# A change to a kernel

A Trainium2 kernel in raw Bass. Each change is traced through the code before it is run; then its result is given, and at the end why.

## The inputs

From the reference program:

~~~python
D_MODEL = 1024
BATCH = 1
SEQ = 512
DEPTH = 1
CHUNK = 64
QBLK = 128
A_QBLK = CHUNK
HEAD_DIM = 64
A_HEADS = 8
A_DIM = A_HEADS * HEAD_DIM
IDX_HEADS = 8
IDX_DIM = 64
TOPK_MAX = 256
B_HEADS = 8
B_DIM = B_HEADS * HEAD_DIM
C_HEADS = 4
C_HEAD_DIM = 128
C_DIM = C_HEADS * C_HEAD_DIM
N_MEM = 256
N_BRANCH = 3
D_FF = ((8 * D_MODEL // 3 + 255) // 256) * 256
REL_BUCKETS = 32
REL_MAX_DIST = 128
EPS = 1e-6
SPLIT_SIZES = (A_DIM, A_DIM, A_DIM, IDX_HEADS * IDX_DIM, IDX_DIM, IDX_HEADS,
               B_DIM, B_DIM, B_DIM, C_DIM, N_BRANCH * D_MODEL)
N_IN = sum(SPLIT_SIZES)
DEPTH_2 = 2
N_A = DEPTH_2 // 2
N_B = DEPTH_2 - N_A
PLE_DIM = 256
ROPE_THETA = 10000.0
A_HEADS_2 = 4
A_DQK = 128
A_DV = 256
A_QK = A_HEADS_2 * A_DQK
A_VW = A_HEADS_2 * A_DV
A_CONV = 4
A_CHUNK = 64
A_COLS = 2 * A_QK + 3 * A_VW + 2 * A_HEADS_2
B_KV_HEADS = 4
B_HD = 128
DILATED_GROUPS = ((128, 1), (512, 4), (2048, 16))
B_GROUPS = len(DILATED_GROUPS)
B_QW = B_GROUPS * B_KV_HEADS * B_HD
def setup_inputs(seed=0):
    out = dict(first_inputs(seed))
    for name, value in second_inputs(seed + 1).items():
        if name != "x":
            out[name + "_2"] = value
    return out
def setup_inputs(seed=0):
    import zlib
    import numpy as np
    out = dict(_drawn_inputs(seed))
    spreads = {}
    factors = {'b_gate': 8.0,
     'g_mem': 8.0,
     'g_mix_post': 3.319,
     'g_ffn_pre': 3.147,
     'g_ffn_post': 4.719,
     'hnorm_a_2': 3.598,
     'norm_kv_2': 8.0,
     'knorm_2': 8.0,
     'norm_b_2': 8.0,
     'qnorm_b_2': 8.0,
     'ple_norm_2': 7.307}
    for name, (base, spread) in spreads.items():
        noise = np.random.default_rng([zlib.crc32(name.encode()), seed]).standard_normal(out[name].shape)
        drawn = base * np.exp(spread * noise) if base else spread * noise
        out[name] = __import__('jax').numpy.asarray(drawn.astype(out[name].dtype))
    for name, factor in factors.items():
        out[name] = (out[name] * factor).astype(out[name].dtype)
    return out
~~~

## The kernel

This version passes the check below. Parts that the changes do not touch are left out, as marked.

~~~python
from contextlib import ExitStack
import math
import numpy as np
import concourse.bass as bass
from concourse import mybir
F32 = mybir.dt.float32
F32R = mybir.dt.float32r
ALU = mybir.AluOpType
ACT = mybir.ActivationFunctionType
AX_X = mybir.AxisListType.X
ds = bass.ds
P = 128
S = 512
NT = S // P
D = 1024
KD = D // P
SLAB = 2048
HALF = 512
# ... lines 19 to 29 left out
C_BQ, C_BV, C_CQ, C_GATE = 2120, 3144, 3656, 4168
STAGES = [("mk", 2), ("mv", 2), ("cq", 2), ("ik", 1), ("iq", 2), ("aqk", 4), ("av", 2), ("bqk", 4),
          ("bv", 2), ("gate", 24), ("wout", 4), ("ffn_in", NF), ("ffn_out", NF // 2),
          ("gt2", 1), ("qk2", 4), ("v2", 4), ("o2", 4), ("z2", 4), ("wout2", 4), ("pp0", 1), ("pg0", 4),
          ("kv3", 4), ("q3", 6), ("z3", 2), ("wout3", 2), ("pp1", 1), ("pg1", 4)]
WHOLE = ("wout", "ffn_out", "pp0", "pp1")
SHARES = {"wout": (0, 1), "ffn_out": (0, 1), "pp0": (4, 4), "pp1": (4, 4), "gt2": (0, 1), "o2": (8, 0), "z2": (8, 8), "kv3": (2, 6), "q3": (0, 12), "pg0": (8, 0),
          "pg1": (8, 0), "wout2": (0, 8), "wout3": (0, 8)}
BASE, EV_A, EV_V, COUNT = {}, {}, {}, dict(STAGES)
def _number_stages():
    g = a = v = 0
    for name, n in STAGES:
        BASE[name], EV_A[name], EV_V[name] = g, a, v
        da, dv = SHARES.get(name, (n, n))
# ... lines 44 to 54 left out
NORMS = {n: i for i, n in enumerate(["mem", "x", "post", "ffn", "fpost", "a2", "g0", "kv3", "g1"])}
# ... lines 56 to 60 left out
SEAMS = {"ffnA": "ffn_in", "a2A": "gt2"}
# ... lines 62 to 82 left out
def constants():
# ... lines 84 to 99 left out
    rope = np.stack([np.cos(ang), np.sin(ang)], 1).astype(np.float32)
# ... lines 101 to 106 left out
    return {"c_sq": sq.reshape(P, -1), "c_onehot": onehot, "c_rope": rope, "c_dil": dil}
# ... lines 108 to 112 left out
BESIDE_A = [("bqk", s, 8 * s, 8) for s in range(4)]
SCORE_STEPS = [6, 7, 8, 9, 10, 11, 14, 15, 16, 17, 18, 19]
IK_W = 72
def in_step(beside, step):
    return [(stage, s, b, k) for stage, s, first, steps in beside for b in range(2) for k in range(KD)
            if first + (KD * b + k) * steps // (2 * KD) == step]
def slabs_begun(beside, step):
# ... lines 120 to 125 stand in the diff
    return 2 if j < 6 else 0
def word_of(u):
    return 4 * (u % 4)
def at(base, i, o, unroll=2):
    return base + o + unroll * i, (base + o) % 2, (base + o) // 2 + unroll // 2 * i
def over_slabs(eng, stage, body, first=0, count=None, unroll=2):
# ... lines 132 to 143 left out
def _program(nc, A, ctx):
    SB0 = 16512
    ARENA = 115
    def place(name, kib, words, dtype=F32, parts=P):
        return nc.alloc_sbuf_tensor_at(name, [parts, words], dtype, offset=SB0 + int(kib * 1024))
    def arena(name, kib, words, dtype=F32, parts=P):
        return place(name, ARENA + kib, words, dtype, parts)
    def sem(name):
        return ctx.enter_context(nc.semaphore(name))
# ... lines 153 to 161 left out
    rope = place("rope", 104.5, NT * 128)
    gain_row = place("gain_row", 108.5, D)
# ... lines 164 to 190 left out
    ROW = NT * D
# ... lines 192 to 200 left out
    mkT, mv = arena("mkT", 64, 4 * N_MEM), arena("mv", 68, 2 * HALF)
    iqT, ikT = arena("iqT", 16, 4 * S), arena("ikT", 24, S)
# ... lines 203 to 209 stand in the diff
    sp_raw, sp_hi, sp_lo = arena("sp_raw", 77, PACK), arena("sp_hi", 87, PACK, F32R), arena("sp_lo", 58, PACK, F32R)
    sums_r = place("sums_r", 103.5, 2 * P, F32R)
    aqk_hi, aqk_lo = arena("aqk_hi", 32, 8 * S, F32R), place("aqk_lo", 0, 8 * S, F32R)
# ... lines 213 to 218 left out
    offset = [arena(f"offset{a}", 53 + 2 * a, S) for a in range(2)]
    prob = [arena(f"prob{a}", 82 + 2 * a, S) for a in range(4)]
    probT = [place(f"probT{a}", 99.5 + 2 * a, S) for a in range(2)]
    early_logits, early_up = (place(n, 99.5 + 2 * a, S) for a, n in enumerate(("early_logits", "early_up")))
# ... lines 223 to 232 left out
    o2, z2 = arena("o2", 33, ROW), arena("z2", 49, ROW)
# ... lines 234 to 248 left out
    q3 = [arena(f"q3{g}", 48 + 8 * g, NT * HALF) for g in range(3)]
# ... lines 250 to 256 left out
    k3R = place("k3_residues", 101.5, 4 * S)
# ... lines 258 to 261 left out
    w_own, w_other, w_gap, w_factor = ([arena(f"{n}{x}", 90 + x + 0.125 * i, 32) for x in range(2)] for i, n in enumerate(("own", "other", "gap", "factor")))
    w_joint, w_part, w_share = ([arena(f"{n}{x}", 90.5 + x + 0.0625 * i, 16) for x in range(2)] for i, n in enumerate(("joint", "part", "share")))
    prob3T = [place(f"prob3T{a}", k, S) for a, k in enumerate((80, 82, 86))]
    prob_y = place("prob_y", 84, S)
    y3_hi, y3_lo = place("y3_hi", 64, 4 * S, F32R), place("y3_lo", 72, 4 * S, F32R)
    banks = ctx.enter_context(nc.psum_tensor("banks", [P, 8, 512], F32))
# ... lines 268 to 273 left out
    ld_vec, ld_const, ld_ident, ld_vec0 = sem("ld_vec"), sem("ld_const"), sem("ld_identity"), sem("ld_first_vec")
    first_rows, first_half_hi = sem("first_rows_loaded"), sem("first_halves_hi")
    root_diag_made, root_row, mk_scaled = sem("root_diagonal_made"), sem("root_row_made"), sem("mk_scaled")
# ... lines 277 to 282 stand in the diff
    ev_a, ev_v = sem("emptied_by_scalar"), sem("emptied_by_vector")
    raw_init = sem("raw_init")
    t_done, t_hi, t_lo = sem("transposed"), sem("transposed_hi"), sem("transposed_lo")
# ... lines 286 to 291 left out
    at_log, at_neg, at_exp, at_norm = sem("logits"), sem("logits_negated"), sem("exponents"), sem("probs")
# ... lines 293 to 298 left out
    st_z, st_ln, st_sp, st_r, st_a, st_am, st_pv, st_hi, st_lo = (sem(n) for n in (
        "stick_z", "stick_ln", "stick_sp", "stick_r", "stick_a", "stick_masked", "stick_pv", "stick_hi", "stick_lo"))
# ... lines 301 to 324 left out
    def wait_tile(eng, stage, t, c=0):
        if t < NT - 1:
            eng.wait_ge(tile_done, (NT - 1) * (GROUP_NO[stage] + c) + t + 1)
        else:
            eng.wait_ge(slab_used, BASE[stage] + COUNT[stage] // GROUPS[stage] * (c + 1))
# ... lines 330 to 342 left out
    def stat_at(buf, u, s):
        x, far_unit, h, i = unit_of(u)
        at_ = 4 * (4 * far_unit + i) + 2 * s + h % 2
        return buf[x][:, at_:at_ + 1]
    def share_at(h, far_unit, i):
        at_ = 2 * (4 * far_unit + i) + h % 2
# ... lines 349 to 357 left out
    def _(sp):
        first = slot_of(raw, 0).rearrange("p (k c) -> p k c", k=KD)
        def first_slab(k0, n, loaded):
            sp.dma_start(first[:, k0:k0 + n], A["w_mem_kv"][k0 * P:(k0 + n) * P, 0:256].rearrange("(k p) c -> p k c", p=P)).then_inc(loaded, 16)
        sp.dma_start(sq[:, 0:P], A["c_sq"][:, 0:P]).then_inc(ld_ident, 16)
        first_slab(0, 4, first_rows)
        for t in range(2):
            sp.dma_start(mem_rows[:, t * D:(t + 1) * D], A["mem"][t * P:(t + 1) * P, :]).then_inc(ld_mem[t], 16)
        first_slab(4, 2, slab_in[0])
        first_slab(6, 2, slab_in[0])
        def load(stage, pieces, first=0, count=None, unroll=2):
            def body(i, s, j):
                g, slot, _ = at(BASE[stage], i, s, unroll)
                if BASE[stage] + s >= 2:
                    sp.wait_ge(lo_made, g - 1)
                for dst, src in pieces(slot, s, j):
                    sp.dma_start(dst, src).then_inc(slab_in[slot], 16)
            over_slabs(sp, stage, body, first, count, unroll)
        def columns(w, c0, rows=D, width=256):
# ... lines 377 to 382 left out
        def load_wide(stage, w, order=(0, 1, 2)):
            per = COUNT[stage] // WIDE[stage]
            for s in range(COUNT[stage]):
# ... lines 386 to 388 left out
                sp.wait_ge(lo_made, g - 1)
# ... lines 390 to 401 left out
        for row, v in ((40, A["norm_b_2"]), (48, A["ple_norm_2"][0]), (56, A["ple_norm_2"][1]), (V_BGATE, A["b_gate"])):
            sp.dma_start(vec_rows[row:row + v.shape[0] // P, :], v.rearrange("(k p) -> k p", p=P)).then_inc(ld_vec, 16)
        for t in (0, 2):
            sp.dma_start(R3[:, t:t + 2], A["x"][t * P:(t + 2) * P, :].rearrange("(t p) d -> p t d", p=P)).then_inc(ld_x[t // 2], 16)
            if t == 0:
                load("mv", columns(A["w_mem_kv"], HALF), 0, 1)
        sp.dma_start(sq[:, P:], A["c_sq"][:, P:]).then_inc(ld_const, 16)
        load("mv", columns(A["w_mem_kv"], HALF), 1, 1)
        load("cq", columns(w_in, C_CQ))
        load("ik", index_pieces)
        load("iq", columns(w_in, C_IQ))
        load("aqk", columns(w_in, C_AQ))
# ... lines 414 to 419 stand in the diff
                branch, col0 = s % 3, (2 * i + s // 3) * P
                up = A[("w_up_a", "w_up_b", "w_up_c")[branch]]
                sp.wait_ge(lo_made, g - 1)
                sp.dma_start(slot_of(raw, slot, KD * P).rearrange("p (k c) -> p k c", k=KD),
                             w_in[:, ds(C_GATE + branch * D + col0, P)].rearrange("(k p) c -> p k c", p=P)).then_inc(slab_in[slot], 16)
                sp.dma_start(slot_of(raw, slot, 12 * P)[:, KD * P:].rearrange("p (k c) -> p k c", k=4),
                             up[:, ds(col0, P)].rearrange("(k p) c -> p k c", p=P)).then_inc(slab_in[slot], 16)
        load("wout", full_rows(A["w_out"]))
# ... lines 428 to 431 left out
        load("ffn_out", full_rows(A["w_ffn_out"]))
# ... lines 433 to 436 left out
        load("gt2", gate_pieces)
        load("qk2", columns(A["w_in_a_2"], 0))
        load_wide("v2", A["w_in_a_2"][:, 1024:2048])
        load_wide("o2", A["w_in_a_2"][:, 2048:3072])
        load_wide("z2", A["w_in_a_2"][:, 3072:4096])
# ... lines 442 to 446 left out
        sp.wait_ge(ev_a, EV_A["kv3"] + 2)
        sp.wait_ge(ev_v, EV_V["kv3"] + 6)
        sp.dma_start(v_scratch.ap().rearrange("(t p) f -> p t f", p=P), v3[:].rearrange("p (t f) -> p t f", t=NT)).then_inc(v_out, 16)
        load("z3", columns(A["w_in_b_2"], 3 * HALF))
        sp.wait_ge(v_out, 16)
        sp.wait_ge(rp_T, 12)
        sp.dma_start(v3R[:], v_scratch.ap().rearrange("(j c) f -> j (c f)", c=4)).then_inc(v_in, 16)
        load_wide("wout3", A["w_out_b_2"])
        def statistics(x):
            sp.wait_ge(dl_exp, 16 * (x + 1))
            sp.dma_start(near_scratch[x].ap().rearrange("(t p) w -> p t w", p=P), w_own[x][:, 0:16].rearrange("p (t w) -> p t w", t=NT)).then_inc(st_out, 16)
            sp.dma_start(far_scratch[x].ap().rearrange("(j c) w -> j (c w)", c=4), w_own[x][:, 16:32]).then_inc(st_out, 16)
            sp.wait_ge(st_out, 32 * (x + 1))
            sp.dma_start(w_other[x][:, 0:16].rearrange("p (t w) -> p t w", t=NT), far_scratch[x].ap().rearrange("(t p) w -> p t w", p=P)).then_inc(st_in, 16)
            sp.dma_start(w_other[x][:, 16:32], near_scratch[x].ap().rearrange("(j c) w -> j (c w)", c=4)).then_inc(st_in, 16)
# ... lines 462 to 465 left out
        for c in range(2):
            for t in range(NT):
                sp.wait_ge(r_cols, 8 + 4 * c + t + 1)
                sp.dma_start(A["out"][t * P:(t + 1) * P, HALF * c:HALF * (c + 1)], R3[:, t, HALF * c:HALF * (c + 1)]).then_inc(out_done, 16)
        sp.wait_ge(out_done, 128)
    @block.gpsimd
    def _(pool):
        pool.memset(half_neg[:], -0.5).then_inc(raw_init, 1)
        def split_lo(g0, g1):
            def one(g, slot):
                pool.wait_ge(hi_made, g + 1)
                pool.tensor_tensor(slot_of(w_lo, slot), slot_of(raw, slot), slot_of(w_hi, slot).bitcast(F32),
                                   ALU.subtract).then_inc(lo_made, 1)
# ... lines 479 to 634 left out
    def _(pe):
        def mm(out, lhsT, rhs, start, stop, **kw):
            return pe.matmul(out, lhsT, rhs, start=start, stop=stop, **kw)
# ... lines 638 to 641 left out
        def transposes(name, rows, tiles, tok_tiles=NT, first=0, first_tile=0):
# ... lines 643 to 663 left out
        def wait_slab(stage, i, s, j, unroll=2, whole=True):
# ... lines 665 to 673 left out
        def transposed_ahead(name, rows, tok_tiles=NT, begun=False):
# ... lines 675 to 689 left out
        def in_quarters(stage, s, ready=None):
# ... lines 691 to 699 left out
        def gemm_T(stage, x_hi, x_lo, kt=KD, tok=S, first=0, count=None, after=None, whole=True):
# ... lines 701 to 712 left out
        def gemm_wide(stage, c, x_hi, x_lo, half, kt=KD, ready=None, bank_free=None, between=None, after_tile=None):
            per = kt // 4
            for s in range(per):
# ... lines 716 to 720 left out
                for t in range(NT):
                    if s == 0 and bank_free is not None:
                        bank_free(t)
                    for k in range(4 * s, 4 * s + 4):
                        if t == 0 and ready is not None:
                            ready(k)
                        at_ = slice(k * S + t * P, k * S + (t + 1) * P)
# ... lines 728 to 736 left out
        def gemm_rows(stage, x_hi, x_lo, kt=KD, tok=S, width=256, first=0, count=None, after=None, between=None, whole=True, begun=0):
            def body(i, s, j, ready=None):
# ... lines 739 to 741 left out
                tiles = tok // P
                order = [(t, k) for t in range(tiles) for k in range(kt)] if tok == S else [(t, k) for k in range(kt) for t in range(tiles)]
                for t, k in order[begun:]:
# ... lines 745 to 747 left out
                    at_ = slice(k * tok + t * P, k * tok + (t + 1) * P)
# ... lines 749 to 820 left out
        U_C, U_A, U_D = 0, 16, 48
        for step in range(16 + LAG_OUT):
# ... lines 823 to 846 left out
            for j, pair, t in score_pairs(step):
# ... lines 848 to 851 left out
                for b in range(2):
                    rows = slice(64 * b, 64 * b + 64)
# ... lines 854 to 861 left out
        def pair_logits(n):
            pe.wait_ge(at_neg, U_A + n)
            passes = ((aqk_hi, aqk_hi), (aqk_hi, aqk_lo), (aqk_lo, aqk_hi))
            for no, (queries, keys) in enumerate(passes):
                for m in (n, n + 1):
                    h, t = head_and_tile(m)
                    rows = slice(64 * (m % 2), 64 * (m % 2) + 64)
# ... lines 869 to 871 left out
                    if no == 2:
                        ins.then_inc(at_log, 1)
        def pair_outputs(n):
            pe.wait_ge(at_trc, U_A + n + 2)
            if n == 0:
                pe.wait_ge(ev_a, EV_A["bqk"])
                pe.wait_ge(ev_v, EV_V["bqk"])
# ... lines 879 to 893 left out
        for step in range(32 + LAG_OUT):
# ... lines 895 to 917 left out
        def gate_slab(i, s):
            slot = wait_slab("gate", i, s, s + 6 * i, 6)
            gate_logits(slot, 2 * slot, 0, KD)
            gate_up(slot, 2 * slot + 1, s, 0, 4).then_inc(slab_used, 1)
        EARLY = BASE["gate"] % 2
        def early_products(first, stop):
            for n in range(first, stop):
# ... lines 925 to 931 left out
                else:
                    if n == KD:
                        pe.wait_ge(early_out, 1)
                    ins = gate_up(EARLY, 1, 0, n - KD, n - KD + 1)
                    if n == KD + 3:
                        ins.then_inc(slab_used, 1)
# ... lines 938 to 947 stand in the diff
                off = (kt - jt) * P
                ins = mm(stick_tiles(h)[jt][:, off:], sums_r[:, 0:P] if jt == kt else sums_r[:, P:2 * P],
                         part[:, TILE_AT[kt]:TILE_AT[kt] + TILE_N[kt]], False, part is sp_lo and kt == NT - 1, skip_group_check=True)
            return ins
        def stick_pair(p):
# ... lines 953 to 955 left out
            for kt in range(NT):
                for b in range(2):
                    h = 2 * p + b
                    ins = mm(banks[64 * b:64 * b + 64, 0, kt * P:], bv[:, kt * HALF + h * 64:kt * HALF + (h + 1) * 64],
                             stick_a[h % 4][:, TILE_AT[kt]:TILE_AT[kt] + TILE_N[kt]], kt == 0, kt == NT - 1, skip_group_check=True)
            ins.then_inc(st_pv, 1)
        def first_stick_z():
            pe.wait_ge(at_lo, 8)
            pe.wait_ge(ev_a, EV_A["bv"] + 1)
# ... lines 965 to 971 left out
        for step in range(1, 8 + 2):
# ... lines 973 to 978 left out
            if step == 3:
                pe.wait_ge(ev_a, EV_A["gate"])
# ... lines 981 to 1008 left out
        gate_up(1 - EARLY, 0, 1, 0, 4).then_inc(slab_used, 1)
        pe.wait_ge(lo_made, BASE["gate"] + 3)
        gate_logits(EARLY, 2 * EARLY, 0, KD)
        gate_up(EARLY, 2 * EARLY + 1, 2, 0, 4).then_inc(slab_used, 1)
# ... lines 1013 to 1017 left out
        def gemm_whole(stage, x_hi, x_lo, ready=None, ahead_of_last=None):
# ... lines 1019 to 1024 left out
            for s, products in turns:
# ... lines 1026 to 1028 left out
                for q, t in products:
# ... lines 1030 to 1038 left out
                    at_ = slice(k * S + t * P, k * S + (t + 1) * P)
# ... lines 1040 to 1056 left out
        def by_halves(name, slabs):
            for half, t0 in (("A", 0), ("B", 2)):
# ... lines 1059 to 1062 left out
                for n, (bank, blocks, weights_of, made) in enumerate(slabs):
                    for b, k in [(b, k) for k0 in (0, 4) for b in range(blocks) for k in range(k0, k0 + 4)]:
# ... lines 1065 to 1070 left out
                        at_ = slice(k * S + c.start, k * S + c.stop)
# ... lines 1072 to 1121 left out
        gemm_wide("z2", 1, h_hi, h_lo, 1, after_tile={(0, 0): gate_columns, (1, 2): lambda: head_logits(0)})
        for step in range(1, 4 + 1):
# ... lines 1124 to 1151 left out
        def gated_addition(g_name, gate_stage, plain_stage, p_hi, p_lo, between=None):
            def rows_ahead(first, count):
                for k in range(first, first + count):
                    bank = transposed_bank(g_name, k)
# ... lines 1156 to 1178 left out
                  bank_free=lambda t: pe.wait_ge(t_lo, TR["kv3"] + t + 1), after_tile={(0, 2): columns_1})
        gemm_wide("kv3", 1, hk_hi, hk_lo, 1, between=normalised_0, after_tile={(1, 1): normalised_1})
        def rope_transposes(group):
            half = (group + 1) % 2
# ... lines 1183 to 1216 left out
        def pair_of_logits(pair):
            bank = logit_bank(pair)
# ... lines 1219 to 1257 left out
        def turned(group):
# ... lines 1259 to 1262 left out
            bank = 4 + group % 2
# ... lines 1264 to 1270 left out
        def head_outputs(group):
# ... lines 1272 to 1287 left out
            else:
                if h == 0:
                    pe.wait_ge(v_in, 16)
                rows = out.rearrange("p (j c) -> p j c", c=4)
# ... lines 1292 to 1297 left out
        def head_products(k, tiles):
            pe.wait_ge(lo_made, g + 1)
            pe.wait_ge(at_lo, 8 + k + 1)
            for t in tiles:
                at_ = slice(k * S + t * P, k * S + (t + 1) * P)
# ... lines 1303 to 1331 left out
    def _(act):
# ... lines 1333 to 1336 left out
        for rows, v in ((slice(V_CONV, V_CONV + 16), A["conv_a_2"][0:2]), (slice(V_CONV + 16, V_HEAD), A["conv_a_2"][2:4])):
# ... lines 1338 to 1344 left out
        def split_hi(i, stage, s, unroll=2):
            if BASE[stage] + s + 1 >= SLABS:
                return
            g, slot, turn = at(BASE[stage], i, s + 1, unroll)
            words = {BASE["ik"]: KD * IK_W, BASE["gt2"]: KD * P}.get(BASE[stage] + s + 1, SLAB)
            act.wait_ge(slab_in[slot], 32 * (turn + 1))
            if BASE[stage] + s + 1 >= 2:
                act.wait_ge(slab_used, g - 1)
            act.activation(slot_of(w_hi, slot, words), slot_of(raw, slot, words), ACT.Copy).then_inc(hi_made, 1)
        def each_slab(stage, empty, first=0, count=None, unroll=2, split_first=True):
# ... lines 1355 to 1366 left out
        def to_T(dst, tok=S, scale=1.0, shift=0):
            def empty(i, s, j, slot):
                act.activation(dst[:, ds((2 * j + shift) * tok, tok)], banks[:, 2 * slot, 0:tok], ACT.Copy, scale=scale).then_inc(ev_a, 1)
            return empty
        def to_rows(dst, width, tiles=NT):
            rows = dst[:].rearrange("p (t d) -> p t d", d=width)
# ... lines 1373 to 1380 left out
        def sigmoid_rows(dst):
            rows = dst[:].rearrange("p (t d) -> p t d", d=D)
# ... lines 1383 to 1396 left out
        def split_group(stage, c, split_first=True):
# ... lines 1398 to 1407 left out
        def half_hi(name, gain, first, tiles):
            c = slice(0, 256) if name[-1] == "A" else slice(256, 512)
            for k in range(first, tiles):
                act.wait_ge(t_done, TR[name] + k + 1)
                act.activation(h_hi[:, k * S + c.start:k * S + c.stop], banks[:, transposed_bank(name, k), c], ACT.Copy,
                               scale=col[:, gain + k:gain + k + 1]).then_inc(t_hi, 1)
        def transposed_hi(name, tiles, gain, dst, tok=S, first=0):
            for k in range(first, tiles):
                n = TR[name] + k
                act.wait_ge(t_done, n + 1)
                scale = 1.0 if gain is None else col[:, gain + k:gain + k + 1]
                act.activation(dst[:, k * tok:(k + 1) * tok], banks[:, transposed_bank(name, k), 0:tok], ACT.Copy, scale=scale).then_inc(t_hi, 1)
# ... lines 1420 to 1423 left out
        def copy_probs(u, dst, n, tr=None):
# ... lines 1425 to 1427 left out
            act.activation(dst[:, 0:n], banks[:, 6, 0:n], ACT.Copy).then_inc(at_trc, 1)
        U_C, U_A, U_D = 0, 16, 48
        def first_halves(stage, s):
            g = BASE[stage] + s
            at_ = (g % 2) * SLAB
            if g >= 2:
                act.wait_ge(slab_used, g - 1)
# ... lines 1435 to 1438 left out
            act.activation(w_hi[:, at_:at_ + SLAB // 2], raw[:, at_:at_ + SLAB // 2], ACT.Copy).then_inc(first_half_hi, 1)
            if g:
                act.activation(w_hi[:, at_ + SLAB // 2:at_ + SLAB], raw[:, at_ + SLAB // 2:at_ + SLAB], ACT.Copy).then_inc(hi_made, 1)
# ... lines 1442 to 1445 left out
        act.activation(w_hi[:, SLAB // 2:SLAB], raw[:, SLAB // 2:SLAB], ACT.Copy).then_inc(hi_made, 1)
# ... lines 1447 to 1457 left out
        act.wait_ge(slab_used, BASE["mk"] + 2)
        to_T(mkT, N_MEM)(0, 1, 1, (BASE["mk"] + 1) % 2)
# ... lines 1460 to 1463 left out
        act.wait_ge(slab_used, BASE["mv"] + 1)
# ... lines 1465 to 1467 left out
        split_hi(0, "mv", 1)
        act.wait_ge(col_made, 4)
        transposed_hi("x", 4, V_GAIN["x"], h_hi)
        transposed_hi("x", KD, V_GAIN["x"], h_hi, first=4)
        act.wait_ge(slab_used, BASE["mv"] + 2)
# ... lines 1473 to 1480 stand in the diff
            for stage, s in slabs_finished(slabs, step):
                act.wait_ge(slab_used, BASE[stage] + s + 1)
                empty[stage, s](0, s, s, (BASE[stage] + s) % 2)
            for stage, s in slabs_begun(slabs, step):
                split_hi(0, stage, s)
        def index_keys(i, s, j, slot):
            act.activation(ikT[0:64, :], banks[0:64, 2 * slot, :], ACT.Copy)
            act.activation(ikT[64:128, :], banks[0:64, 2 * slot, :], ACT.Copy).then_inc(ev_a, 1)
        def index_relus(step):
            for j, pair, t in score_pairs(step):
# ... lines 1491 to 1493 left out
                for b in range(2):
                    at_ = 2 * (j % 2) + b
                    act.activation(relu[:, at_ * S:at_ * S + (t + 1) * P], banks[:, score_bank(j) + b, 0:(t + 1) * P], ACT.Relu,
                                   scale=0.125).then_inc(x_relu, 1)
        def selected_hi(i, s, j, slot):
            for b in range(2):
                ins = act.activation(aqk_hi[:, ds((2 * j + b) * S, S)], banks[:, 2 * slot + b, :], ACT.Copy,
                                     scale=0.125 if s < 2 else 1.0)
            ins.then_inc(ev_a, 1)
        each_slab("ik", index_keys)
        empty_c = {("iq", 0): to_T(iqT), ("iq", 1): to_T(iqT), ("aqk", 0): selected_hi}
        for step in range(16 + LAG_OUT):
# ... lines 1506 to 1511 left out
            if (step - LAG_OUT) % 4 == 3 and step >= LAG_OUT:
                h = (step - LAG_OUT) // 4
                act.wait_ge(at_out, U_C + 4 * h + 4)
                act.activation(yc_hi[:, h * S:(h + 1) * S], banks[:, 7, :], ACT.Copy).then_inc(at_hi, 1)
            beside(BESIDE_C, step, empty_c)
        index_relus(15 + LAG_OUT)
        beside(BESIDE_C, 16 + LAG_OUT, empty_c)
        act.wait_ge(x_acc, 24)
        act.wait_ge(bias_out, 16)
        act.dma_start(bias[:].rearrange("p (h j) -> p h j", h=8), bass.AP(scratch, 1, [[1, P], [SPAN, 8], [1, S]])).then_inc(ld_bias, 16)
# ... lines 1522 to 1528 stand in the diff
                copy_probs(u, probT[u % 2], (head_and_tile(step - LAG_T)[1] + 1) * P)
            if step < 32:
                exponents(U_A + step, prob[(U_A + step) % 4], (head_and_tile(step)[1] + 1) * P)
            if (step - LAG_OUT) % 8 == 7 and step >= LAG_OUT:
# ... lines 1533 to 1539 stand in the diff
        def chained(ins):
            links[0] += 1
            ins.then_inc(chain_a, 1)
            return links[0]
        for step in range(8 + 2):
            if step < 8:
# ... lines 1546 to 1550 left out
                for n, c in enumerate((LATER, FIRST)):
                    act.wait_ge(st_z, 2 * step + n + 1)
                    made.append(chained(act.activation(e[:, c], z[:, c], ACT.Abs)))
                for n, c in enumerate((LATER, FIRST)):
                    act.wait_ge(chain_a, made[n])
                    made[n] = chained(act.activation(e[:, c], e[:, c], ACT.Exp, scale=-1.0))
            if step == 5:
                act.wait_ge(early_gate_done, 1)
                act.activation(early_logits[:], banks[:, 1, :], ACT.Copy).then_inc(early_out, 1)
            if step == 7:
                act.wait_ge(slab_used, BASE["gate"] + 1)
                act.activation(early_up[:], banks[:, 1, :], ACT.Copy).then_inc(early_out, 1)
            for n, c in enumerate((LATER, FIRST)):
# ... lines 1564 to 1567 left out
                    h = step - 1
                    act.wait_ge(st_r, 2 * h + n + 1)
                    act.activation(stick_a[h % 4][:, c], flat[:, stick_at(h) + c.start:stick_at(h) + c.stop], ACT.Exp).then_inc(st_a, 1)
# ... lines 1571 to 1576 stand in the diff
                pair = (step - 3) // 2
                if pair == 3:
                    split_hi(0, "gate", 1, 6)
                act.wait_ge(st_pv, pair + 1)
# ... lines 1581 to 1587 stand in the diff
            act.wait_ge(ev_v, EV_V["gate"] + j - 1)
            ft = 2 * i + s // 3
            act.activation(gate[slot][:], banks[:, 2 * slot, :] if logits is None else logits, ACT.Sigmoid,
                           bias=col[:, ds(V_BGATE + KD * (s % 3) + ft, 1)]).then_inc(ev_a, 1)
        def gate_slab(i, s, split=True, logits=None):
            if split:
                split_hi(i, "gate", s, 6)
            g, slot, _ = at(BASE["gate"], i, s, 6)
            act.wait_ge(slab_used, g + 1)
            gate_of(i, s, s + 6 * i, slot, logits)
        act.wait_ge(early_out, 1)
        gate_slab(0, 0, False, early_logits[:])
        gate_slab(0, 1, False, banks[:, 1, :])
# ... lines 1601 to 1606 stand in the diff
        def scaled_rows(norm, first):
            act.wait_ge(n_rs, PRE_ROOTS[norm])
            for t in range(first, NT):
                m = NT * NORMS[norm] + t
                act.activation(xs[:, t * D:(t + 1) * D], R3[:, t], ACT.Copy, scale=rstd[:, m:m + 1]).then_inc(n_xs_act, 1)
        def projection_squares(stage, post, pre, name, split_first, split_second):
            def projected(t):
                wait_tile(act, stage, t)
                act.activation(junk[:], flat[:, 1024 * t:1024 * t + 1024], ACT.Square, scale=D ** -0.5,
                               accum_out=sum_at(post, t)).then_inc(n_sq, 1)
                act.wait_ge(n_sq, squares_no(post, t, False))
            def updated(t):
                act.wait_ge(r_tile, NT * (stage == "ffn_out") + t + 1)
                act.activation(junk[:], R3[:, t], ACT.Square, scale=D ** -0.5, accum_out=sum_at(pre, t)).then_inc(n_sq, 1)
# ... lines 1621 to 1639 left out
        act.dma_start(gain_row[:], A["g_ffn_post"].partition_broadcast(P)).then_inc(ld_gain, 16)
        def ffn_gate(i, s, j, slot):
            act.wait_ge(ev_v, EV_V["ffn_in"] + j)
            act.activation(ff_sig[:], banks[:, 2 * slot, :], ACT.Sigmoid).then_inc(ev_a, 1)
        act.preload_act_table_set("sigmoid_and_others")
        for s in range(2):
            act.wait_ge(slab_used, BASE["ffn_in"] + s + 1)
# ... lines 1647 to 1652 left out
        act.wait_ge(ev_v, EV_V["gt2"])
        act.dma_start(gain_row[:, 0:P], A["knorm_2"].partition_broadcast(P)).then_inc(ld_gain, 16)
        act.dma_start(gain_row[:, P:2 * P], A["qnorm_b_2"].partition_broadcast(P)).then_inc(ld_gain, 16)
        def conv_sigmoid(i, s, j, slot):
# ... lines 1657 to 1659 left out
            act.activation(convsig[1][:], conv[1][:], ACT.Sigmoid).then_inc(ev_a, 1)
        act.wait_ge(slab_used, BASE["qk2"])
# ... lines 1662 to 1704 left out
        for step in range(4 + 2):
# ... lines 1706 to 1760 left out
        def rope_squares(group):
            stage, c = ("kv3", 0) if group == 0 else ("q3", group - 1)
            half = 0 if group == 0 else (group + 1) % 2
            for t in range(NT):
                wait_tile(act, stage, t, c)
                m = NT * NORMS["kv3"] + t
                act.activation(rope_sq[:, t * HALF:(t + 1) * HALF], banks[:, 4 * half + t, :], ACT.Square,
                               scale=rstd[:, m:m + 1] if group == 0 else 1.0).then_inc(rp_sq, 1)
# ... lines 1769 to 1777 left out
        def rope_copies(group):
            half = (group + 1) % 2
# ... lines 1780 to 1815 left out
            wait_tile(act, "kv3", t, 1)
# ... lines 1817 to 1858 left out
    def _(dve):
# ... lines 1860 to 1864 left out
        def each_slab(stage, empty, first=0, count=None):
# ... lines 1866 to 1870 left out
        def to_T(dst, tok=S, scale=1.0):
            def empty(i, s, j, slot):
                dve.tensor_scalar(dst[:, ds((2 * j + 1) * tok, tok)], banks[:, 2 * slot + 1, 0:tok], scale, None, ALU.mult).then_inc(ev_v, 1)
            return empty
        def to_rows(dst, width, tiles=NT):
            rows = dst[:].rearrange("p (t d) -> p t d", d=width)
# ... lines 1877 to 1891 left out
        def mean_squares(norm, tiles=NT, first=0):
# ... lines 1893 to 1906 left out
        def scaled_rows(norm, root_no, src, dst, tiles=NT):
# ... lines 1908 to 1910 left out
        def half_lo(name, gain, first, tiles):
            c = slice(0, 256) if name[-1] == "A" else slice(256, 512)
            for k in range(first, tiles):
                at_ = slice(k * S + c.start, k * S + c.stop)
# ... lines 1915 to 1917 left out
        def transposed_lo(name, tiles, gain, hi, lo, tok=S, first=0):
            for k in range(first, tiles):
                n = TR[name] + k
                dve.wait_ge(t_hi, n + 1)
                scale = 1.0 if gain is None else col[:, gain + k:gain + k + 1]
# ... lines 1923 to 1932 left out
        U_C, U_A, U_D = 0, 16, 48
# ... lines 1934 to 1961 left out
        def beside(slabs, step, empty):
            for stage, s in slabs_finished(slabs, step):
                dve.wait_ge(slab_used, BASE[stage] + s + 1)
                empty[stage, s](0, s, s, (BASE[stage] + s) % 2)
# ... lines 1966 to 1969 left out
        def index_sums(step):
            for j, pair, t in score_pairs(step):
                for b in range(2):
                    h, at_ = 2 * pair + b, 2 * (j % 2) + b
# ... lines 1974 to 1982 left out
        def selected_low(i, s, j, slot):
            dve.wait_ge(ev_a, EV_A["aqk"] + s + 1)
# ... lines 1985 to 1990 left out
        for step in range(16 + LAG_OUT):
            index_sums(step - 2)
            if step < 16:
                u = U_C + step
                dve.wait_ge(at_log, u + 1)
# ... lines 1996 to 2008 left out
        for step in (14, 15):
# ... lines 2010 to 2020 left out
        def select(n):
            rnd, phase, t = n // 6, n // 3 % 2, 1 + n % 3
            c = slice(ROW_AT[t], ROW_AT[t] + (t + 1) * P)
# ... lines 2024 to 2033 left out
        for n, (stage, s, empty) in enumerate(to_empty):
# ... lines 2035 to 2037 left out
            if n_now == n_select:
                dve.wait_ge(selected, n_select)
                for t in range(1, NT):
                    ins = dve.tensor_scalar(score_row(t), work[:, ROW_AT[t]:ROW_AT[t] + (t + 1) * P], TAKEN, NEG, ALU.not_equal, ALU.mult)
# ... lines 2042 to 2048 stand in the diff
                n = (t + 1) * P
                dve.wait_ge(at_log, u + 1)
                dve.wait_ge(at_tr, u - 3)
                dve.wait_ge(offset_made, step + 1)
                dve.tensor_tensor_reduce(out=prob[u % 4][:, 0:n], in0=banks[:, 4 + u % 2, 0:n], in1=offset[step % 2][:, 0:n], scale=-1.0,
                                         scalar=3.0e38, op0=ALU.add, op1=ALU.min,
                                         accum_out=negmax[:, word_of(u):word_of(u) + 1]).then_inc(at_neg, 1)
            if 1 <= step <= 32:
                normalise(U_A + step - 1, prob[(U_A + step - 1) % 4], (head_and_tile(step - 1)[1] + 1) * P)
# ... lines 2058 to 2064 stand in the diff
            for n, c in enumerate((LATER, FIRST)) if step < 8 else ():
                at_z = stick_at(step)
                dve.wait_ge(st_ln, 2 * step + n + 1)
# ... lines 2068 to 2083 left out
                dve.tensor_tensor(sp_lo[:, c], sp_raw[:, c], sp_hi[:, c].bitcast(F32), ALU.subtract).then_inc(st_sl, 1)
            if step == 0:
                dve.wait_ge(slab_used, BASE["bv"] + 2)
                to_rows(bv, HALF)(0, 1, 1, (BASE["bv"] + 1) % 2)
            if step >= 3 and step % 2 == 1:
                pair = (step - 3) // 2
                dve.wait_ge(st_hi, pair + 1)
                dve.tensor_tensor(yb_lo[:, pair * S:(pair + 1) * S], banks[:, 0, :], yb_hi[:, pair * S:(pair + 1) * S].bitcast(F32),
                                  ALU.subtract).then_inc(st_lo, 1)
        def gated(i, s, up=None):
            g, slot, _ = at(BASE["gate"], i, s, 6)
            j, ft, branch = s + 6 * i, 2 * i + s // 3, s % 3
            dve.wait_ge(ev_a, EV_A["gate"] + j + 1)
# ... lines 2097 to 2102 left out
            if branch == 2:
# ... lines 2104 to 2106 left out
                dve.tensor_tensor(lo, summed[:], hi.bitcast(F32), ALU.subtract).then_inc(lo_merged, 1)
# ... lines 2108 to 2116 left out
        def projection(stage, post, pre, gains_loaded, tiles_before, name):
            dve.wait_ge(ld_gain, gains_loaded)
# ... lines 2119 to 2123 left out
            def pre_mean(t, tiles=1):
                dve.wait_ge(n_sq, squares_no(post, t + tiles - 1, True))
# ... lines 2126 to 2187 left out
        for s in range(COUNT["qk2"]):
            slot = (BASE["qk2"] + s) % 2
            dve.wait_ge(slab_used, BASE["qk2"] + s + 1)
            for b in range(2):
                f, bank, acc = 2 * s + b, banks[:, 2 * slot + b, :], conv[b]
# ... lines 2193 to 2239 left out
        for step in range(4 + 2):
# ... lines 2241 to 2300 left out
        def rope_tables(gain):
# ... lines 2302 to 2304 left out
            for half in range(2):
                cos, sin = cos_sin[:, :, 0, :], cos_sin[:, :, 1, :]
                own, other = (gains[:, s, :].unsqueeze(1).broadcast_to([P, NT, 64]) for s in (half, 1 - half))
# ... lines 2308 to 2311 left out
        def rope_rows(group):
            dst = k3 if group == 0 else q3[group - 1]
            half = 0 if group == 0 else (group + 1) % 2
            for t in range(NT):
                bank, turned = banks[:, 4 * half + t, :], rope_u[t % 2]
# ... lines 2317 to 2337 left out
            wait_tile(dve, "kv3", t, 1)
            dve.tensor_scalar(v3[:, t * HALF:(t + 1) * HALF], banks[:, 4 + t, :], root_of("kv3", t), None, ALU.mult).then_inc(ev_v, 1)
# ... lines 2340 to 2466 left out
~~~

## The check

Each version is built for the chip and then run in the instruction-level simulator with its race detector on. The run must end, and the outputs must be finite and agree with the reference within bounds. A version can fail by a data race, a semaphore race, a deadlock, NaN or inf, wrong values, a read of memory that it has not written, or a refusal by the build. The simulator fills memory that was never written with NaN and refuses most reads of bytes that still belong to an earlier tile.

## Change 1, to the kernel above

~~~diff
--- before.py
+++ after.py
@@ -120,6 +120,8 @@
     return [p[:2] for p in in_step(beside, step - 1) if p[2:] == (0, 0)]
 def slabs_finished(beside, step):
     return [p[:2] for p in in_step(beside, step - 1) if p[2:] == (1, KD - 1)]
+def stick_parts(step):
+    return [(n // 2, n % 2) for n in range(8) if 8 * (n // 2 + 1) + n % 2 == step]
 def score_pairs(step):
     return [(j, j // 3, 1 + j % 3) for j, at_step in enumerate(SCORE_STEPS) if at_step == step]
 def score_bank(j):
@@ -203,7 +205,11 @@
     relu = arena("relu", 74, 4 * S)
     iw_row = arena("iw_row", 26, S, parts=8)
     masks, work = arena("masks", 48, PACK), arena("work", 53, PACK)
-    bqkT = arena("bqkT", 16, 8 * S)
+    q_stack = arena("q_stack", 16, 8 * S, F32R)
+    k_twice_hi = [[place(f"k_twice_hi{x}{b}", k, S, F32R) for b, k in enumerate(at_)] for x, at_ in enumerate(((0, 2), (4, 12)))]
+    k_twice_lo = [[place(f"k_twice_lo{x}{b}", k, S, F32R) for b, k in enumerate(at_)] for x, at_ in enumerate(((8, 10), (104.5, 106.5)))]
+    k_late_hi = [place(f"k_late_hi{x}", k, S, F32R) for x, k in enumerate((6, 14))]
+    k_late_lo = [place(f"k_late_lo{x}", k, S, F32R) for x, k in enumerate((108.5, 110.5))]
     yb_hi, yb_lo = arena("yb_hi", 16, 4 * S, F32R), arena("yb_lo", 24, 4 * S, F32R)
     bv = arena("bv", 64, NT * HALF)
     stick_a = [arena(f"stick_a{n}", k, PACK) for n, k in enumerate((72, 82, 48, 53))]
@@ -277,6 +283,7 @@
     ld_x, ld_mem = [sem("ld_x0"), sem("ld_x1")], [sem("ld_mem0"), sem("ld_mem1")]
     ld_onehot, bias_out, ld_bias, ld_gain, ld_p = (sem(n) for n in ("ld_onehot", "bias_out", "ld_bias", "ld_gain", "ld_p"))
     ld_gates, ld_late, x_again = sem("ld_gates"), sem("ld_late"), sem("x_loaded_again")
+    stick_hi_made, k_twice = sem("stick_hi_made"), [sem(f"keys_twice{n}") for n in range(3)]
     row_out, row_in = sem("stabiliser_row_out"), sem("stabiliser_rows_in")
     slab_in = [sem("slab_in0"), sem("slab_in1")]
     hi_made, lo_made, slab_used = sem("hi_made"), sem("lo_made"), sem("slab_used")
@@ -414,6 +421,12 @@
         load("av", columns(w_in, C_AV))
         load("bqk", columns(w_in, C_BQ))
         load("bv", columns(w_in, C_BV))
+        sp.wait_ge(ev_a, EV_A["bqk"] + 3)
+        sp.wait_ge(ev_v, EV_V["bqk"] + 3)
+        for x in range(2):
+            for tiles in (k_twice_hi[x], k_twice_lo[x]):
+                sp.dma_start(tiles[0][64:128, :], tiles[0][0:64, :]).then_inc(k_twice[0], 16)
+                sp.dma_start(tiles[1][0:64, :], tiles[1][64:128, :]).then_inc(k_twice[0], 16)
         with sp.Fori(0, KD // 2) as i:
             for s in range(6):
                 g, slot, _ = at(BASE["gate"], i, s, 6)
@@ -938,10 +951,13 @@
         def stick_tiles(h):
             return [flat[:, stick_at(h) + TILE_AT[kt]:stick_at(h) + TILE_AT[kt] + TILE_N[kt]] for kt in range(NT)]
         def stick_z_mm(h, tiles):
-            rows = slice(64 * (h % 2), 64 * (h % 2) + 64)
+            x, b = h // 2 % 2, h % 2
+            if h in (0, 4, 6):
+                pe.wait_ge(k_twice[h // 2 - 1 if h else 0], 128)
             for kt in tiles:
-                ins = mm(stick_tiles(h)[kt], bqkT[rows, (4 + h // 2) * S + kt * P:(4 + h // 2) * S + (kt + 1) * P],
-                         bqkT[rows, (h // 2) * S + kt * P:(h // 2 + 1) * S], kt != 3, False, skip_group_check=True)
+                queries = q_stack[:, h * S + kt * P:(h + 1) * S]
+                mm(stick_tiles(h)[kt], k_twice_hi[x][b][:, kt * P:(kt + 1) * P], queries, kt != 3, False, skip_group_check=True)
+                ins = mm(stick_tiles(h)[kt], k_twice_lo[x][b][:, kt * P:(kt + 1) * P], queries, False, False, skip_group_check=True)
             ins.then_inc(st_z, 1)
         def stick_sums(h, part, pairs):
             for jt, kt in pairs:
@@ -1473,8 +1489,6 @@
         to_rows(mv, HALF, 2)(0, 1, 1, (BASE["mv"] + 1) % 2, root_mem)
         split_hi(0, "cq", 0)
         each_slab("cq", to_T(cqT), split_first=False)
-        act.dma_start(rope[:].rearrange("p (t c) -> p t c", t=NT), A["c_rope"].rearrange("(t p) b c -> p t (b c)", p=P)).then_inc(ld_late, 16)
-        act.dma_start(gain_row[:], A["g_mix_post"].partition_broadcast(P)).then_inc(ld_gain, 16)
         for b in range(2):
             act.dma_start(gate_bias[0:4, b:b + 1], A["b_gate_a_2"][4 * b:4 * b + 4].rearrange("(h o) -> h o", o=1)).then_inc(ld_gates, 16)
         def beside(slabs, step, empty):
@@ -1522,7 +1536,24 @@
         each_slab("aqk", selected_hi, 1, 1)
         each_slab("aqk", selected_hi, 2, 2)
         each_slab("av", to_rows(av, HALF))
-        empty_a = {("bqk", s): to_T(bqkT, scale=0.125 if s < 2 else 1.0) for s in range(4)}
+        def stick_hi(s, b):
+            bank = banks[:, 2 * ((BASE["bqk"] + s) % 2) + b, :]
+            if b == 0:
+                act.wait_ge(slab_used, BASE["bqk"] + s + 1)
+            if s < 2:
+                act.activation(q_stack[0:64, (4 * s + 2 * b) * S:(4 * s + 2 * b + 1) * S], bank[0:64], ACT.Copy, scale=0.125)
+                ins = act.activation(q_stack[64:128, (4 * s + 2 * b + 1) * S:(4 * s + 2 * b + 2) * S], bank[64:128], ACT.Copy, scale=0.125)
+            elif s == 2:
+                act.wait_ge(at_log, U_A + 24)
+                act.activation(k_twice_hi[b][0][0:64, :], bank[0:64], ACT.Copy)
+                ins = act.activation(k_twice_hi[b][1][64:128, :], bank[64:128], ACT.Copy)
+            else:
+                act.wait_ge(at_log, U_A + 32)
+                ins = act.activation(k_late_hi[b][:], bank, ACT.Copy)
+            ins.then_inc(stick_hi_made, 1)
+            if b == 1:
+                act.wait_ge(stick_hi_made, 2 * s + 2)
+                act.sem_inc(ev_a, 1)
         for step in range(32 + LAG_OUT):
             if 0 <= step - LAG_T < 32:
                 u = U_A + step - LAG_T
@@ -1533,7 +1564,10 @@
                 pair = (step - LAG_OUT) // 8
                 act.wait_ge(at_out, U_A + 8 * pair + 8)
                 act.activation(ya_hi[:, pair * S:(pair + 1) * S], banks[:, 7, :], ACT.Copy).then_inc(at_hi, 1)
-            beside(BESIDE_A, step, empty_a)
+            for s, b in stick_parts(step):
+                stick_hi(s, b)
+            for stage, s in slabs_begun(BESIDE_A, step):
+                split_hi(0, stage, s)
         each_slab("bv", to_rows(bv, HALF), 0, 1)
         split_hi(0, "bv", 1)
         act.preload_act_table_set("natural_log_exp_and_others")
@@ -1571,6 +1605,12 @@
             if step == 0:
                 act.wait_ge(slab_used, BASE["bv"] + 2)
                 to_rows(bv, HALF)(0, 1, 1, (BASE["bv"] + 1) % 2)
+            if step in (1, 3):
+                x = step // 2
+                for twice, late in ((k_twice_hi[x], k_late_hi[x]), (k_twice_lo[x], k_late_lo[x])):
+                    for b in range(2):
+                        for half in range(2):
+                            act.dma_start(twice[b][64 * half:64 * half + 64, :], late[64 * b:64 * b + 64, :]).then_inc(k_twice[1 + x], 16)
             if step == 2:
                 split_hi(0, "gate", 0, 6)
             if step >= 3 and step % 2 == 1:
@@ -1581,7 +1621,7 @@
                 act.activation(yb_hi[:, pair * S:(pair + 1) * S], banks[:, 0, :], ACT.Copy).then_inc(st_hi, 1)
         act.wait_ge(st_r, 16)
         act.preload_act_table_set("sigmoid_and_others")
-        act.wait_ge(at_log, 48)
+        act.wait_ge(st_z, 16)
         def rows_again(t):
             act.dma_start(R3[:, t], A["x"][t * P:(t + 1) * P, :]).then_inc(x_again, 16)
         def gate_of(i, s, j, slot, logits=None):
@@ -1601,6 +1641,8 @@
         for s in range(2, 6):
             gate_slab(0, s)
             rows_again(s - 2)
+        act.dma_start(gain_row[:], A["g_mix_post"].partition_broadcast(P)).then_inc(ld_gain, 16)
+        act.dma_start(rope[:].rearrange("p (t c) -> p t c", t=NT), A["c_rope"].rearrange("(t p) b c -> p t (b c)", p=P)).then_inc(ld_late, 16)
         with act.Fori(1, KD // 2) as i:
             for s in range(6):
                 gate_slab(i, s)
@@ -2042,7 +2084,24 @@
                 ins.then_inc(mask_made, 1)
             dve.wait_ge(slab_used, BASE[stage] + s + 1)
             empty(0, s, s, (BASE[stage] + s) % 2)
-        empty_a = {("bqk", s): to_T(bqkT, scale=0.125 if s < 2 else 1.0) for s in range(4)}
+        def stick_low(s, b):
+            bank = banks[:, 2 * ((BASE["bqk"] + s) % 2) + b, :]
+            dve.wait_ge(stick_hi_made, 2 * s + b + 1)
+            if s == 2:
+                dve.wait_ge(at_log, U_A + 24)
+            for half in range(2) if s < 3 else ():
+                own, other = slice(64 * half, 64 * half + 64), slice(64 - 64 * half, 128 - 64 * half)
+                if s < 2:
+                    c = slice((4 * s + 2 * b + half) * S, (4 * s + 2 * b + half + 1) * S)
+                    out, high = q_stack[other, c], q_stack[own, c]
+                else:
+                    out, high = k_twice_lo[b][half][own, :], k_twice_hi[b][half][own, :]
+                ins = dve.scalar_tensor_tensor(out=out, in0=bank[own], scalar=0.125 if s < 2 else 1.0, in1=high.bitcast(F32),
+                                               op0=ALU.mult, op1=ALU.subtract)
+            if s == 3:
+                ins = dve.tensor_tensor(k_late_lo[b][:], bank, k_late_hi[b][:].bitcast(F32), ALU.subtract)
+            if b == 1:
+                ins.then_inc(ev_v, 1)
         for step in range(32 + LAG_OUT):
             if step < 32:
                 u, t = U_A + step, head_and_tile(step)[1]
@@ -2058,7 +2117,8 @@
             if (step - LAG_OUT) % 8 == 7 and step >= LAG_OUT:
                 pair = (step - LAG_OUT) // 8
                 output_lo(5 + pair, banks[:, 7, :], ya_hi, ya_lo, pair)
-            beside(BESIDE_A, step, empty_a)
+            for s, b in stick_parts(step - 1):
+                stick_low(s, b)
         each_slab("bv", to_rows(bv, HALF), 0, 1)
         dve.tensor_copy(sums_r[:], sq[:, SQ["ntri"] * P:(SQ["ntri"] + 2) * P]).then_inc(sums_made, 1)
         for step in range(8 + 2):
~~~

### Trace

1. Hunks, in order.
   - `stick_parts(step)`: pairs (s, b) at step 8(s+1)+b.
   - Buffers: `bqkT` gives way to `q_stack` (arena 16, 16 KiB) and twelve 2 KiB key tiles over 0–16 and 104.5–112.5 KiB.
   - Semaphores `stick_hi_made` and `k_twice[0..2]`.
   - SP: eight copies that duplicate key halves.
   - PE: `stick_z_mm` does two 128-row products per tile.
   - ACT: rope and `gain_row` loads move later; `stick_hi` replaces `to_T`; late-key copies at steps 1 and 3; wait `at_log` 48 becomes `st_z` 16.
   - DVE: `stick_low` replaces `to_T`.

2. Do the step ranges reach every part? `stick_low` runs at `stick_parts(step - 1)`, so (3,1) needs step 34. `index_relus(15 + LAG_OUT)` must serve the last entry of `SCORE_STEPS`, 19, and the PE loop `range(16 + LAG_OUT)` must include step 19, so LAG_OUT is 4. The loop reaches step 35 and (3,1) runs. The last `output_lo`, which gives the eighth `at_lo`, comes at step 35, behind it on the same queue.

3. Counts. `ev_a` rises once per s through `act.sem_inc`, after `act.wait_ge(stick_hi_made, 2 * s + 2)`, so the sequencer increment does not run ahead of the engine. `ev_v` rises at b == 1. Both give 4, matching the ("bqk", 4) stage. `k_twice[0]`: 2 x 2 x 2 copies of 16 = 128, as waited at h = 0. `k_twice[1]` and `[2]`: 2 x 2 x 2 x 16 = 128, waited at h = 4 and 6 through index h // 2 - 1 = 1, 2. The counts close.

4. Arithmetic. For head h, q_hi goes to rows `own` and q_lo to rows `other` of column block h: for s=1, b=1, half=1, block 4+2+1 = 7. The key tile has the same 64 rows in both halves, so the 128-row contraction gives k_hi(q_hi+q_lo), and the second product adds k_lo(q_hi+q_lo). For h = 3, x = 1 and b = 1, which is the tile written at (s=2, b=1, half 1). Values are right. The two DVE inputs `bank[own]` and `high` start on the same partitions, and only one is in PSUM, as the Trainium skill's PSUM page requires.

5. PSUM bank conflict between ACT and DVE? DVE waits `2 * s + b + 1`, so it reads bank b after ACT has copied it. ACT then moves to bank b+1, a different bank. Nothing collides there.

6. Overlay on `aqk_lo` (0–16 KiB: query blocks at 0–8, key blocks at 8–16). Tiles at 0, 2, 4, 8, 10, 12 hold the queries and keys of pairs 0 to 2. ACT waits `at_log, U_A + 24`, eight units per pair, so their reads are done; DVE waits likewise. Tiles at 6 and 14 belong to pair 3 and wait `U_A + 32`. The increment sits on the third pass, the last to read. It closes.

7. Late copies. At ACT step 1, `st_z` 4 has been waited, so heads 0 and 1 are finished with x = 0; at step 3, `st_z` 8 covers heads 2 and 3. The source `k_late_lo` was written by DVE before `at_lo` reached 8, which `first_stick_z` waits and `st_z` carries to ACT. The source `k_late_hi` was covered by `stick_hi_made` 8. The moved rope and gain loads overwrite 104.5–106.5 and 108.5–112.5 after `st_z` 16, when all heads are done. The tenant of 106.5–108.5 is left out.

8. Who else owns arena 16–32? `yb_hi = arena("yb_hi", 16, 4 * S)` and `yb_lo = arena("yb_lo", 24, 4 * S)`. In the old layout block p held the queries of pair p and block 4+p the keys of pair p, so writing `yb_hi` and `yb_lo` of pair p overwrote only what pair p had finished with. In `q_stack`, block h is head h. `yb_hi` pair p lands on block p, head p, already finished: pair 0 on head 0, pair 3 on head 3. `yb_lo` pair p lands on block 4+p, the queries of head 4+p.

9. Is head 4 finished when `yb_lo` pair 0 is written? DVE at step 3: `pair = 0`, `dve.wait_ge(st_hi, 1)`, then writes `yb_lo[:, 0:S]`, the bytes of `q_stack[:, 4 * S:5 * S]`. Earlier in that step it waits `st_ln` up to 2*3+2 = 8, which is head 3. `st_hi` 1 comes from ACT step 3 after `st_pv` 1; ACT has then waited `st_z` 8, head 3 again. ACT waits for head 4 (`st_z` 9, 10) only at step 4, behind the `yb_hi` copy.

10. Could PE issue the z products of head 4 before the PV products of pair 0? The loop body is partly left out. `first_stick_z` precedes `for step in range(1, 8 + 2)`, which fits z of head `step` for steps 1 to 7 and sums of head step - 1. Pair 3 needs `stick_a` of head 7, made at ACT step 8, so it falls at PE step 9, giving pair p at step 2p+3 and pair 0 at step 3. The `if step == 3: pe.wait_ge(ev_a, EV_A["gate"])`, which frees bank 0 for PV, agrees. Head 4's z then falls at step 4, after `st_pv` reaches 1, and the printed lines show no `st_lo` wait in `stick_z_mm`. The read of `q_stack` block 4 by PE and the write of `yb_lo` pair 0 by DVE are unordered.

11. The other pairs. At DVE step 5, `st_ln` 12 proves z of head 5 read before block 5 is overwritten; at step 7, block 6 is covered by `st_ln` 16. Step 9, block 7, is covered too. Only pair 0 against head 4 lies open.

12. Weighing: counts, overlays and copies close. The reuse of arena 24–26 by `yb_lo` pair 0 while head 4's queries are still awaited is the fault. If DVE wins, wrong logits would follow, but the unordered write and read are met first. The left-out PE loop lines leave some doubt, since z running a step further ahead would close it. The forecast is a data race.

Verdict before the run: it fails with a data race (chance of passing: 22 in 100).

### Result

The version was refused by the build.

~~~text
ValueError: only gpsimd can initiate dmas that cast (dtypes that differ, or float32r to float32r), but attempted to cast in_=AP(tensor=SBTensorHandle(name='k_twice_hi00_97', shape=VecI64([128, 512]), dtype=dt.float32r, base_partition=0, manual_sbuf_range=(16512, 18560), manual_base_name='k_twice_hi00', donated_from=None), offset=0, ap=[[512, 64], [1, 512]], const_val=None, runtime_checks=(), dep_tracking_offset=None) to out=AP(tensor=SBTensorHandle(name='k_twice_hi00_97', shape=VecI64([128, 512]), dtype=dt.float32r, base_partition=0, manual_sbuf_range=(16512, 18560), manual_base_name='k_twice_hi00', donated_from=None), offset=32768, ap=[[512, 64], [1, 512]], const_val=None, runtime_checks=(), dep_tracking_offset=None)
  line 2524, in kernel: build(nc, aps)
  line 145, in build: _program(nc, A, ctx)
  line 364, in _program: @block.sync
  line 428, in _: sp.dma_start(tiles[0][64:128, :], tiles[0][0:64, :]).then_inc(k_twice[0], 16)
~~~

## Trying a fix

The message refuses the first SP copy: `in_` and `out` both name `k_twice_hi00`, dtype `float32r`, 64 rows each, and only GpSimd may issue a DMA counted as a cast. The DMA page of the Trainium skill agrees: a float32r destination always casts. Change 1 declared these tiles F32R and added the copies on SP; its ACT copies from `k_late_hi` and `k_late_lo` repeat the slip. The bytes are already split, so an F32 view of both ends supplies a plain copy on the same queues.

Step 10 names a second fault, not yet reported: `yb_lo` pair 0 lands on head 4's queries. Exchanging blocks 3 and 4 puts head 3, covered by `st_ln` 8, there. Head 4 then lies under `yb_hi` pair 3, written at step 9. A new wait could close a cycle through left-out lines.

~~~diff
--- before.py
+++ after.py
@@ -123,4 +123,6 @@
 def stick_parts(step):
     return [(n // 2, n % 2) for n in range(8) if 8 * (n // 2 + 1) + n % 2 == step]
+def query_block(h):
+    return {3: 4, 4: 3}.get(h, h)
 def score_pairs(step):
     return [(j, j // 3, 1 + j % 3) for j, at_step in enumerate(SCORE_STEPS) if at_step == step]
@@ -426,6 +428,6 @@
         for x in range(2):
             for tiles in (k_twice_hi[x], k_twice_lo[x]):
-                sp.dma_start(tiles[0][64:128, :], tiles[0][0:64, :]).then_inc(k_twice[0], 16)
-                sp.dma_start(tiles[1][0:64, :], tiles[1][64:128, :]).then_inc(k_twice[0], 16)
+                sp.dma_start(tiles[0][64:128, :].bitcast(F32), tiles[0][0:64, :].bitcast(F32)).then_inc(k_twice[0], 16)
+                sp.dma_start(tiles[1][0:64, :].bitcast(F32), tiles[1][64:128, :].bitcast(F32)).then_inc(k_twice[0], 16)
         with sp.Fori(0, KD // 2) as i:
             for s in range(6):
@@ -956,5 +958,5 @@
                 pe.wait_ge(k_twice[h // 2 - 1 if h else 0], 128)
             for kt in tiles:
-                queries = q_stack[:, h * S + kt * P:(h + 1) * S]
+                queries = q_stack[:, query_block(h) * S + kt * P:(query_block(h) + 1) * S]
                 mm(stick_tiles(h)[kt], k_twice_hi[x][b][:, kt * P:(kt + 1) * P], queries, kt != 3, False, skip_group_check=True)
                 ins = mm(stick_tiles(h)[kt], k_twice_lo[x][b][:, kt * P:(kt + 1) * P], queries, False, False, skip_group_check=True)
@@ -1542,6 +1544,7 @@
                 act.wait_ge(slab_used, BASE["bqk"] + s + 1)
             if s < 2:
-                act.activation(q_stack[0:64, (4 * s + 2 * b) * S:(4 * s + 2 * b + 1) * S], bank[0:64], ACT.Copy, scale=0.125)
-                ins = act.activation(q_stack[64:128, (4 * s + 2 * b + 1) * S:(4 * s + 2 * b + 2) * S], bank[64:128], ACT.Copy, scale=0.125)
+                lower, upper = (query_block(4 * s + 2 * b + half) * S for half in range(2))
+                act.activation(q_stack[0:64, lower:lower + S], bank[0:64], ACT.Copy, scale=0.125)
+                ins = act.activation(q_stack[64:128, upper:upper + S], bank[64:128], ACT.Copy, scale=0.125)
             elif s == 2:
                 act.wait_ge(at_log, U_A + 24)
@@ -1611,5 +1614,5 @@
                     for b in range(2):
                         for half in range(2):
-                            act.dma_start(twice[b][64 * half:64 * half + 64, :], late[64 * b:64 * b + 64, :]).then_inc(k_twice[1 + x], 16)
+                            act.dma_start(twice[b][64 * half:64 * half + 64, :].bitcast(F32), late[64 * b:64 * b + 64, :].bitcast(F32)).then_inc(k_twice[1 + x], 16)
             if step == 2:
                 split_hi(0, "gate", 0, 6)
@@ -2093,5 +2096,6 @@
                 own, other = slice(64 * half, 64 * half + 64), slice(64 - 64 * half, 128 - 64 * half)
                 if s < 2:
-                    c = slice((4 * s + 2 * b + half) * S, (4 * s + 2 * b + half + 1) * S)
+                    block = query_block(4 * s + 2 * b + half)
+                    c = slice(block * S, (block + 1) * S)
                     out, high = q_stack[other, c], q_stack[own, c]
                 else:
~~~

Both ends of all sixteen distinct-tile and in-tile key copies become F32, so the cast refusal should go, and no byte or count changes. The exchanged blocks keep `q_stack` at 16 KiB and order every overwrite behind waits already printed. Two risks remain: the build may object to float32r products reading bytes that a plain F32 DMA wrote, and left-out tenants or `ld_late` counts may hide another fault. Passing is somewhat likelier than not. Chance of passing: 52 in 100.

The patched version passed the check.

The run confirms that the F32 views lift the refusal; the patched version was not run on a chip. The patch cures that fault and gives up no part of the change. "all sixteen" is false: SP issues eight such copies and ACT sixteen, 24 in all, and each of them is patched. Calling step 10 "a second fault" is a guess at left-out PE lines; no run tested the exchange of blocks 3 and 4 alone.

## Why change 1 failed

The rule stands in the message and on the Trainium skill's DMA page: a DMA into a float32r destination counts as a cast whatever its source, and a cast belongs to GpSimd's queue. Before the change `bqkT` was plain F32 and no key halves were copied, so these DMAs did not exist. Nothing needs converting: ACT and DVE already wrote the tiles as `F32R`, and the products still read them so.

On a chip. The build refuses this version, so no program exists and nothing reaches a chip.

The trace in hindsight. Steps 3 and 7 passed over the fault, and in step 12 "counts, overlays and copies close" is false of the copies. Step 3 counted their increments to 128, and step 7 ordered the sources of the late ones. Neither asked whether the queue may issue such operands. The declarations `place(f"k_twice_hi{x}{b}", k, S, F32R)` stood in the same diff as the copies. Step 4 checked operands for DVE only.

The race of steps 8 to 10 was never shown by a run: the first was refused before it could be met, and the patched version had already moved the blocks. With part of the PE loop left out it stays likely and no more. Even if real, it would come after the refusal, so step 12 was wrong to call that reuse "the fault" and to forecast a data race as the result.

To carry over. When a change adds a DMA, check the dtypes of both ends, as the DMA is given them, against the issuing queue: dtypes that differ and any float32r destination count as a cast, which only gpsimd may issue. Where the bytes need no conversion, plain float32 views let a copy between SBUF tiles, as here, stay on its queue.
